# A change to a kernel

A Trainium2 kernel in Tile. Each change is traced through the code before it is run; then its result is given, and at the end why.

## The inputs

From the reference program:

~~~python
D_MODEL = 1024
BATCH = 1
SEQ = 256
DEPTH = 2
N_A_LAYERS = DEPTH // 2
N_B_LAYERS = DEPTH - N_A_LAYERS
N_DENSE_LAYERS = (DEPTH + 1) // 2
N_MOE_LAYERS = DEPTH // 2
SB_HEADS = 16
SB_HEAD_DIM = D_MODEL // SB_HEADS
DIFF_HEADS = 8
DIFF_HEAD_DIM = D_MODEL // (2 * DIFF_HEADS)
DIFF_V_DIM = 2 * DIFF_HEAD_DIM
LAMBDA_INIT_STD = 0.1
ROPE_THETA = 500000.0
ROPE_DIM = DIFF_HEAD_DIM // 4
D_FF_DENSE = 2816
N_EXPERTS = 8
TOP_K = 2
D_FF_EXPERT = 3584
BLOCK = 128
RMS_EPS = 1e-5
kernel_name = "yoco_stickbreaking_diffattn_moe_trunk"
_drawn_inputs = setup_inputs
def setup_inputs(seed: int = 0) -> dict:
    key = jax.random.key(seed)
    ks = jax.random.split(key, 24)
    f32 = jnp.float32
    D = D_MODEL
    def w(k, shape, fan_in):
        return jax.random.normal(k, shape, f32) * (fan_in ** -0.5)
    def gain(k, shape):
        return 1.0 + 0.02 * jax.random.normal(k, shape, f32)
    kv_width = 2 * DIFF_HEADS * DIFF_HEAD_DIM + DIFF_HEADS * DIFF_V_DIM
    return {
        "x": jax.random.normal(ks[0], (BATCH, SEQ, D), f32),
        "sb_norm_g": gain(ks[1], (N_A_LAYERS, D)),
        "sb_w_qkv": w(ks[2], (N_A_LAYERS, D, 3 * SB_HEADS * SB_HEAD_DIM), D),
        "sb_w_o": w(ks[3], (N_A_LAYERS, SB_HEADS * SB_HEAD_DIM, D), SB_HEADS * SB_HEAD_DIM),
        "kv_norm_g": gain(ks[4], (D,)),
        "diff_w_kv": w(ks[5], (D, kv_width), D),
        "diff_norm_g": gain(ks[6], (N_B_LAYERS, D)),
        "diff_w_q": w(ks[7], (N_B_LAYERS, D, 2 * DIFF_HEADS * DIFF_HEAD_DIM), D),
        "diff_lambda_q1": LAMBDA_INIT_STD * jax.random.normal(ks[8], (N_B_LAYERS, DIFF_HEAD_DIM), f32),
        "diff_lambda_k1": LAMBDA_INIT_STD * jax.random.normal(ks[9], (N_B_LAYERS, DIFF_HEAD_DIM), f32),
        "diff_lambda_q2": LAMBDA_INIT_STD * jax.random.normal(ks[10], (N_B_LAYERS, DIFF_HEAD_DIM), f32),
        "diff_lambda_k2": LAMBDA_INIT_STD * jax.random.normal(ks[11], (N_B_LAYERS, DIFF_HEAD_DIM), f32),
        "diff_subln_g": gain(ks[12], (N_B_LAYERS, DIFF_V_DIM)),
        "diff_w_o": w(ks[13], (N_B_LAYERS, DIFF_HEADS * DIFF_V_DIM, D), DIFF_HEADS * DIFF_V_DIM),
        "ffn_norm_g": gain(ks[14], (DEPTH, D)),
        "dense_w_gate_up": w(ks[15], (N_DENSE_LAYERS, D, 2 * D_FF_DENSE), D),
        "dense_w_down": w(ks[16], (N_DENSE_LAYERS, D_FF_DENSE, D), D_FF_DENSE),
        "moe_w_router": w(ks[17], (N_MOE_LAYERS, D, N_EXPERTS), D),
        "moe_w_gate_up": w(ks[18], (N_MOE_LAYERS, N_EXPERTS, D, 2 * D_FF_EXPERT), D),
        "moe_w_down": w(ks[19], (N_MOE_LAYERS, N_EXPERTS, D_FF_EXPERT, D), D_FF_EXPERT),
        "final_norm_g": gain(ks[20], (D,)),
    }
def setup_inputs(seed=0):
    import zlib
    import numpy as np
    out = dict(_drawn_inputs(seed))
    spreads = {}
    factors = {'diff_norm_g': 2.787,
     'diff_lambda_k1': 8.0,
     'diff_lambda_q2': 8.0,
     'final_norm_g': 8.721,
     'diff_subln_g': 3.769}
    for name, (base, spread) in spreads.items():
        noise = np.random.default_rng([zlib.crc32(name.encode()), seed]).standard_normal(out[name].shape)
        drawn = base * np.exp(spread * noise) if base else spread * noise
        out[name] = __import__('jax').numpy.asarray(drawn.astype(out[name].dtype))
    for name, factor in factors.items():
        out[name] = (out[name] * factor).astype(out[name].dtype)
    return out
~~~

## The kernel

This version passes the check below.

~~~python
import math
from contextlib import ExitStack
import numpy as np
import concourse.bass as bass
import concourse.tile as tile
from concourse import mybir
from concourse._compat import with_exitstack
F32 = mybir.dt.float32
F32R = mybir.dt.float32r
I32 = mybir.dt.int32
AF = mybir.ActivationFunctionType
ALU = mybir.AluOpType
AX = mybir.AxisListType
PSUM = bass.MemoryType.PSUM
D = 1024
S = 256
FF = 2816
NE = 8
FE = 3584
EPS = 1e-5
LAMBDA_INIT = 0.8 - 0.6 * math.exp(-0.3)
BIG = 2.0 ** 100
RAW_BUFS = 9
SPLIT_BUFS = 4
_WIDTHS = [("ident", 128), ("mask_a", 128), ("mask_b", 128), ("neg_tri", 128), ("neg_one", 128), ("one", 128),
           ("before", 128), ("slots", 256), ("cos", 32), ("sin", 32), ("less", 64)]
_COLS, _at = {}, 0
for _n, _w in _WIDTHS:
    _COLS[_n] = (_at, _w)
    _at += _w
N_CONST = _at
def make_consts():
    c = np.zeros((128, N_CONST), np.float32)
    def put(name, a):
        lo, w = _COLS[name]
        c[:, lo:lo + w] = np.broadcast_to(a, (128, w))
    i = np.arange(128)
    put("ident", np.eye(128))
    put("mask_a", np.where(i[:, None] < i[None, :], 0.0, -BIG))
    put("mask_b", np.where(i[None, :] <= i[:, None], 0.0, -BIG))
    put("neg_tri", np.where(i[:, None] >= i[None, :], -1.0, 0.0))
    put("neg_one", -1.0)
    put("one", 1.0)
    put("before", i[:, None] < i[None, :])
    put("slots", np.arange(256)[None, :])
    inv = np.float32(500000.0) ** (-np.arange(0, 16, 2, dtype=np.float32) / np.float32(16))
    ang = np.arange(S, dtype=np.float32)[:, None] * inv[None, :].astype(np.float32)
    cos, sin = np.cos(ang), np.sin(ang)
    put("cos", np.concatenate([cos, cos], 1).reshape(2, 128, 16).transpose(1, 0, 2).reshape(128, 32))
    put("sin", np.concatenate([-sin, sin], 1).reshape(2, 128, 16).transpose(1, 0, 2).reshape(128, 32))
    e = np.arange(NE)
    put("less", (e[None, :] < e[:, None]).reshape(1, 64))
    return c
class Clockwork:
    def __init__(self):
        self.now, self.n, self.due = 0, 0, []
    def later(self, steps, fn, *a):
        self.at(self.now + steps, fn, *a)
    def at(self, step, fn, *a):
        self.due.append((step, self.n, fn, a))
        self.n += 1
    def tick(self):
        self.now += 1
        ready = sorted(x[:2] + (k,) for k, x in enumerate(self.due) if x[0] <= self.now)
        for _, n, _ in ready:
            k = next(k for k, x in enumerate(self.due) if x[1] == n)
            _, _, fn, a = self.due.pop(k)
            fn(*a)
    def flush(self):
        while self.due:
            self.tick()
class Stream:
    def __init__(self, nc, raws, parts, items):
        self.nc, self.raws, self.parts, self.items = nc, raws, parts, items
        self.raw, self.split = {}, {}
        self.loaded = self.done = self.used = 0
    def start(self, n=RAW_BUFS):
        while self.loaded < min(n, len(self.items)):
            self._load()
    def _load(self):
        if self.loaded < len(self.items):
            ap = self.items[self.loaded][0]
            t = self.raws.tile([128, ap.shape[1], ap.shape[2]], F32, name="raw")
            self.nc.sync.dma_start(t, ap)
            self.raw[self.loaded] = t
            self.loaded += 1
    def _split(self):
        i, half = divmod(self.done, 2)
        t, by_column = self.raw[i], self.items[i][1]
        a, b = t.shape[1], t.shape[2]
        if by_column:
            b //= 2
            src = t[:, :, half * b:(half + 1) * b]
        else:
            a //= 2
            src = t[:, half * a:(half + 1) * a]
        hi = self.parts.tile([128, a, b], F32R, name="w_hi")
        lo = self.parts.tile([128, a, b], F32R, name="w_lo")
        self.nc.scalar.copy(hi, src)
        self.nc.vector.tensor_tensor(lo, src, hi.bitcast(F32), op=ALU.subtract)
        self.split[self.done] = (hi, lo)
        self.done += 1
        if half:
            del self.raw[i]
            self._load()
    def next(self, ahead=SPLIT_BUFS - 1):
        while self.done < min(self.used + 1 + ahead, 2 * len(self.items)):
            self._split()
        self.used += 1
        return self.split.pop(self.used - 1)
@with_exitstack
def trunk(ctx: ExitStack, tc: tile.TileContext, a, cst, out, dbg=None):
    nc = tc.nc
    dbg = dbg or {}
    ctx.enter_context(tc.manual_schedule())
    consts = ctx.enter_context(tc.tile_pool(name="consts", bufs=1))
    raws = ctx.enter_context(tc.tile_pool(name="raws", bufs=RAW_BUFS))
    parts = ctx.enter_context(tc.tile_pool(name="parts", bufs=SPLIT_BUFS))
    work = Clockwork()
    def up(w, col, width=512):
        v = w[:, col:col + width].rearrange("(c p) f -> p c f", p=128)
        n = 2048 // width
        return [(v[:, k:k + n], False) for k in range(0, 8, n)]
    def down(w, row, rows, by_column):
        v = w[row:row + rows].rearrange("(c p) f -> p c f", p=128)
        if by_column and rows == 512:
            return [(v[:, :, n * 512:(n + 1) * 512], False) for n in range(2)]
        return [(v[:, k:k + 2], by_column) for k in range(0, rows // 128, 2)]
    wqkv, wo_a = a["sb_w_qkv"][0], a["sb_w_o"][0]
    wkv, wq, wo_b = a["diff_w_kv"], a["diff_w_q"][0], a["diff_w_o"][0]
    wgu, wd = a["dense_w_gate_up"][0], a["dense_w_down"][0]
    egu, ed = a["moe_w_gate_up"][0], a["moe_w_down"][0]
    f_chunks = [(f, min(512, FF - f)) for f in range(0, FF, 512)]
    def o_loads(w):
        v = w.rearrange("(c p) f -> p c f", p=128)
        return [(v[:, 4 * k:4 * k + 4, n * 512:(n + 1) * 512], False) for k in range(2) for n in range(2)]
    items = []
    for part, g in ((0, 0), (1, 0), (0, 1), (1, 1), (2, 0), (2, 1)):
        items += up(wqkv, part * D + g * 512)
    items += o_loads(wo_a)
    for k in range(len(f_chunks) + 1):
        if k < len(f_chunks):
            f, n = f_chunks[k]
            items += up(wgu, f, n) + up(wgu, FF + f, n)
        if k:
            items += down(wd, *f_chunks[k - 1], True)
    for g in range(2):
        items += up(wq, g * 512) + up(wkv, g * 512)
    for g in range(2):
        items += up(wkv, D + g * 512)
    items += o_loads(wo_b)
    def moe_items():
        r = []
        order = [(e, f) for e in range(NE) for f in range(0, FE, 512)]
        for k in range(len(order) + 1):
            if k < len(order):
                e, f = order[k]
                r += up(egu[e], f) + up(egu[e], FE + f)
            if k:
                e, f = order[k - 1]
                r += down(ed[e], f, 512, False)
        return r
    items += moe_items()
    h = consts.tile([128, 2, D], F32)
    C = consts.tile([128, N_CONST], F32)
    grow = consts.tile([64, 128], F32)
    grow0 = consts.tile([32, 128], F32)
    ident_r = consts.tile([128, 128], F32R)
    mask_ra = consts.tile([128, 256], F32R)
    mask_rb = consts.tile([128, 256], F32R)
    gcol = consts.tile([128, 64], F32)
    half_neg = consts.tile([128, 16], F32)
    lam_in = consts.tile([128, 4, 64], F32)
    wr = consts.tile([128, 8, NE], F32)
    pos = consts.tile([128, 2, NE], F32)
    rg = consts.tile([128, 2, NE, 2], F32)
    most_i = consts.tile([128, 1], I32)
    def const(name):
        lo, w = _COLS[name]
        return C[:, lo:lo + w]
    ident = const("ident")
    nc.vector.memset(grow, 0.0)
    nc.vector.memset(grow0, 0.0)
    nc.vector.memset(half_neg, -0.5)
    x_in = a["x"][0].rearrange("(t p) d -> p t d", p=128)
    W = Stream(nc, raws, parts, items)
    gains = [a["sb_norm_g"][0], a["ffn_norm_g"][0], a["kv_norm_g"], a["diff_norm_g"][0]]
    nc.scalar.dma_start(grow0[0:8], gains[0].rearrange("(c p) -> c p", p=128))
    nc.sync.dma_start(h[:, :, :512], x_in[:, :, :512])
    nc.scalar.dma_start(ident, cst[:, :128])
    W.start(1)
    nc.sync.dma_start(h[:, :, 512:], x_in[:, :, 512:])
    W.start(2)
    for k in range(1, 4):
        nc.scalar.dma_start(grow[8 * k:8 * k + 8], gains[k].rearrange("(c p) -> c p", p=128))
    nc.scalar.dma_start(grow[32:33], a["diff_subln_g"])
    W.start(3)
    nc.sync.dma_start(C[:, 128:], cst[:, 128:])
    W.start()
    nc.scalar.preload_act_table_set("natural_log_exp_and_others")
    for k, n in enumerate(["q1", "k1", "q2", "k2"]):
        nc.gpsimd.dma_start(lam_in[:, k], a[f"diff_lambda_{n}"].to_broadcast([128, 64]))
    nc.gpsimd.dma_start(wr, a["moe_w_router"][0].rearrange("(c p) e -> p c e", p=128))
    def late_consts():
        p = zt()
        nc.tensor.transpose(p[:, :64], grow, ident[:64, :64])
        nc.vector.tensor_copy(gcol[:, 8:], p[:, 8:64])
        nc.scalar.copy(ident_r, ident)
        for k in range(2):
            nc.scalar.copy(mask_ra[:, k * 128:(k + 1) * 128], const("mask_a"))
            nc.scalar.copy(mask_rb[:, k * 128:(k + 1) * 128], const("mask_b"))
    rms = ctx.enter_context(tc.tile_pool(name="rms", bufs=2))
    def rsqrt(dst, ss, n, width):
        m = rms.tile([128, 16], F32, name="ms")
        nc.vector.tensor_scalar(m[:, :n], ss, 1.0 / width, EPS, op0=ALU.mult, op1=ALU.add)
        nc.gpsimd.tensor_tensor(dst, m[:, :n], half_neg[:, :n], op=ALU.pow)
    def row_scale(r, rq=None):
        ss = rms.tile([128, 2, 2], F32, name="ss")
        for n in range(2):
            squares(ss, n)
        finish_scale(ss, r, rq)
    def squares(ss, n):
        for t in range(2):
            sq = rms.tile([128, 512], F32, name="sq", bufs=1)
            nc.scalar.activation(sq, h[:, t, n * 512:(n + 1) * 512], AF.Square, accum_out=ss[:, n, t:t + 1])
    def finish_scale(ss, r, rq=None):
        nc.vector.tensor_tensor(ss[:, 0], ss[:, 0], ss[:, 1], op=ALU.add)
        rsqrt(r, ss[:, 0], 2, D)
        if rq is not None:
            nc.vector.tensor_scalar(rq, r, 0.125, None, op0=ALU.mult)
    def new_r():
        return rms.tile([128, 2], F32, name="r"), rms.tile([128, 2], F32, name="rq")
    mm = ctx.enter_context(tc.tile_pool(name="mm", bufs=4, space=PSUM))
    zp = ctx.enter_context(tc.tile_pool(name="z", bufs=2, space=PSUM))
    op = ctx.enter_context(tc.tile_pool(name="o", bufs=1, space=PSUM))
    def zt():
        return zp.tile([128, 512], F32, name="z")
    def mt():
        return mm.tile([128, 512], F32, name="mm")
    def mm3(p, xh, xl, wh, wl, start, stop):
        nc.tensor.matmul(p, xh, wh, start=start, stop=False)
        nc.tensor.matmul(p, xh, wl, start=False, stop=False)
        nc.tensor.matmul(p, xl, wh, start=False, stop=stop)
    def split_t(ps, src, dsts, c0, scale):
        p = ps()
        pv = p.rearrange("p (c n) -> p c n", c=2)
        for c in range(2):
            for t in range(2):
                nc.tensor.transpose(pv[:, c, t * 128:(t + 1) * 128], src(t, c), ident)
        for hi, lo, g in dsts:
            if g is None:
                nc.scalar.copy(hi[:, c0:c0 + 2], pv)
                nc.vector.tensor_tensor(lo[:, c0:c0 + 2], pv, hi[:, c0:c0 + 2].bitcast(F32), op=ALU.subtract)
                continue
            for c in range(2):
                col = gcol[:, g + scale * c:g + scale * c + 1]
                nc.scalar.activation(hi[:, c0 + c], pv[:, c], AF.Copy, scale=col)
                nc.vector.scalar_tensor_tensor(lo[:, c0 + c], pv[:, c], col, hi[:, c0 + c].bitcast(F32),
                                               op0=ALU.mult, op1=ALU.subtract)
    def to_t(nat, dst, t):
        p = mt().rearrange("p (c n) -> p c n", c=4)
        for c in range(4):
            nc.tensor.transpose(p[:, c], nat[:, t, c * 128:(c + 1) * 128], ident)
        if t:
            nc.vector.tensor_copy(dst[:, :, t * 128:(t + 1) * 128], p)
        else:
            nc.scalar.copy(dst[:, :, t * 128:(t + 1) * 128], p)
    def project(mm, xh, xl, width=512, nsub=4):
        ps = [mm.tile([128, 512], F32, name="mm") for _ in range(2)]
        a_n = 8 // nsub
        for s in range(nsub):
            wh, wl = W.next()
            for t in range(2):
                for k in range(a_n):
                    c = a_n * s + k
                    mm3(ps[t][:, :width], xh[:, c, t * 128:(t + 1) * 128], xl[:, c, t * 128:(t + 1) * 128],
                        wh[:, k], wl[:, k], c == 0, c == 7)
                work.tick()
        return ps
    def transpose_h(ps, dsts, half):
        for q in range(2):
            transpose_q(ps, dsts, 2 * half + q)
    def transpose_q(ps, dsts, q):
        c0 = 2 * q
        split_t(ps, lambda t, c: h[:, t, (c0 + c) * 128:(c0 + c + 1) * 128],
                [(hi, lo, g + c0) for hi, lo, g in dsts], c0, 1)
    def transpose_later(dsts, half):
        for q in range(2):
            work.later(2 + q, transpose_q, zt, dsts, 2 * half + q)
    def out_project(mm, oh, ol, before_last, between):
        ps = {(n, t): mm.tile([128, 512], F32, name="mm") for n in range(2) for t in range(2)}
        for k in range(2):
            if k:
                before_last()
            for n in range(2):
                for s in range(2):
                    wh, wl = W.next()
                    for t in range(2):
                        for j in range(2):
                            c = 4 * k + 2 * s + j
                            mm3(ps[n, t], oh[:, c, t * 128:(t + 1) * 128], ol[:, c, t * 128:(t + 1) * 128],
                                wh[:, j], wl[:, j], c == 0, c == 7)
                        work.tick()
                if k:
                    for t in range(2):
                        hs = h[:, t, n * 512:(n + 1) * 512]
                        nc.vector.tensor_tensor(hs, ps[n, t], hs, op=ALU.add)
                    between(n)
    xtp = ctx.enter_context(tc.tile_pool(name="xt", bufs=2))
    def new_xt():
        return (xtp.tile([128, 8, S], F32R, name="x_hi"), xtp.tile([128, 8, S], F32R, name="x_lo"))
    with ExitStack() as st:
        qk = st.enter_context(tc.tile_pool(name="qk_a", bufs=2))
        sc = st.enter_context(tc.tile_pool(name="sc_a", bufs=2))
        p = zt()
        nc.tensor.transpose(p[:, :32], grow0, ident[:32, :32])
        nc.vector.tensor_copy(gcol[:, :8], p[:, :8])
        xh, xl = new_xt()
        transpose_h(zt, [(xh, xl, 0)], 0)
        for q in range(2):
            work.later(1 + q, transpose_q, zt, [(xh, xl, 0)], 2 + q)
        r, rq = new_r()
        work.later(4, row_scale, r, rq)
        work.later(6, late_consts)
        oh, ol = new_xt()
        def to_heads(ps, scale, eng, dst):
            nat = qk.tile([128, 2, 512], F32, name="nat", bufs=1)
            for t in range(2):
                if eng == "act":
                    nc.scalar.activation(nat[:, t], ps[t], AF.Copy, scale=scale[:, t:t + 1])
                else:
                    nc.vector.tensor_scalar(nat[:, t], ps[t], scale[:, t:t + 1], None, op0=ALU.mult)
            for t in range(2):
                work.later(2 + t, to_t, nat, dst, t)
        def sb_heads(g, qT, kT, v, first, pace, from_values):
            ws, zs, sps = {}, {}, {}
            ob = {}
            def scores(i):
                pr, r0 = i // 2, 64 * (i % 2)
                z = zs[i] = zt()
                q_, k_ = qT[r0:r0 + 64, pr], kT[r0:r0 + 64, pr]
                nc.tensor.matmul(z.rearrange("p (a b) -> p a b", b=256)[:, :, :128], k_[:, :128],
                                 q_.rearrange("p (a b) -> p a b", b=128), start=True, stop=False,
                                 skip_group_check=True)
                nc.tensor.matmul(z[:, 128:256], k_[:, 128:], q_[:, 128:], start=False, stop=False,
                                 skip_group_check=True)
                nc.tensor.matmul(z[:, :256], ident_r, mask_ra, start=False, stop=False, skip_group_check=True)
                e = sc.tile([128, 384], F32, name="e")
                nc.scalar.activation(e, z[:, :384], AF.Abs)
                nc.scalar.activation(e, e, AF.Exp, scale=-1.0)
                nc.scalar.activation(e, e, AF.Ln, bias=1.0)
                sp = sps[i] = sc.tile([128, 384], F32, name="sp")
                nc.vector.scalar_tensor_tensor(sp, z[:, :384], 0.0, e, op0=ALU.max, op1=ALU.add)
            def weights(i):
                z, sp = zs.pop(i), sps.pop(i)
                nc.tensor.matmul(z[:, :384], const("neg_tri"), sp, start=False, stop=False, skip_group_check=True)
                nc.tensor.matmul(z[:, 256:384], const("neg_one"), sp[:, 128:256], start=False, stop=True,
                                 skip_group_check=True)
                w = ws[i] = qk.tile([128, 384], F32, name="w", bufs=11)
                nc.scalar.activation(w, z[:, :384], AF.Exp)
            def values(i):
                w = ws.pop(i)
                if i == 0:
                    ob[0] = op.tile([128, 512], F32, name="o0")
                    ob[1] = op.tile([128, 512], F32, name="o1")
                c = slice(i * 64, (i + 1) * 64)
                nc.tensor.matmul(ob[0][:, c], w[:, :128], v[:, 0, c], start=i == 0, stop=i == 7,
                                 skip_group_check=True)
                nc.tensor.matmul(ob[1][:, c], w[:, 256:384], v[:, 0, c], start=i == 0, stop=False,
                                 skip_group_check=True)
                nc.tensor.matmul(ob[1][:, c], w[:, 128:256], v[:, 1, c], start=False, stop=i == 7,
                                 skip_group_check=True)
            def finish():
                nat = qk.tile([128, 2, 512], F32, name="nat", bufs=1)
                nc.scalar.copy(nat[:, 0], ob[0])
                nc.vector.tensor_copy(nat[:, 1], ob[1])
                def turn(q):
                    split_t(zt if g else mt, lambda t, c: nat[:, t, (2 * q + c) * 128:(2 * q + c + 1) * 128],
                            [(oh, ol, None)], 4 * g + 2 * q, 0)
                for q in range(2):
                    work.later(1 + q, turn, q)
            for i in range(8):
                k = int(pace * i)
                work.at(first + k, scores, i)
                work.at(first + k + 2, weights, i)
                last = max(first + k + 5, from_values + i // 2)
                work.at(last, values, i)
            work.at(last + 1, finish)
        base = work.now
        vs = [qk.tile([128, 2, 512], F32, name="v") for _ in range(2)]
        for g in range(2):
            qT = qk.tile([128, 4, S], F32, name="qT")
            kT = qk.tile([128, 4, S], F32, name="kT")
            to_heads(project(mm, xh, xl), rq, "act", qT)
            to_heads(project(mm, xh, xl), r, "dve", kT)
            sb_heads(g, qT, kT, vs[g], base + 20 + 16 * g, 2 - 0.25 * g, base + 41 + 8 * g)
        for v in vs:
            ps = project(mm, xh, xl)
            nc.scalar.activation(v[:, 0], ps[0], AF.Copy, scale=r[:, 0:1])
            nc.vector.tensor_scalar(v[:, 1], ps[1], r[:, 1:2], None, op0=ALU.mult)
        x2 = new_xt()
        out_project(mm, oh, ol, work.flush, lambda n: transpose_later([x2 + (8,)], n))
        xh, xl = x2
        nc.scalar.preload_act_table(AF.Silu)
    if "h1" in dbg:
        nc.sync.dma_start(dbg["h1"].rearrange("(t p) d -> p t d", p=128), h)
    with ExitStack() as st:
        fb = st.enter_context(tc.tile_pool(name="f_sb", bufs=2))
        r, _ = new_r()
        work.later(5, row_scale, r)
        hts = {}
        def dense_down(k, after):
            ht, hl = hts.pop(k)
            n_c = f_chunks[k][1] // 128
            for n in range(2):
                ps = [mm.tile([128, 512], F32, name="mm") for _ in range(2)]
                for s in range(n_c // 2):
                    wh, wl = W.next()
                    for t in range(2):
                        for j in range(2):
                            c = 2 * s + j
                            mm3(ps[t], ht[:, c, t * 128:(t + 1) * 128], hl[:, c, t * 128:(t + 1) * 128],
                                wh[:, j], wl[:, j], c == 0, c == n_c - 1)
                        work.tick()
                for t in range(2):
                    hs = h[:, t, n * 512:(n + 1) * 512]
                    nc.vector.tensor_tensor(hs, ps[t], hs, op=ALU.add)
                after(n)
        def turn_f(sg, ht, hl, q):
            split_t(zt, lambda t, c: sg[:, t, (2 * q + c) * 128:(2 * q + c + 1) * 128],
                    [(ht, hl, None)], 2 * q, 0)
        n_f = len(f_chunks)
        xk, xq = new_xt(), None
        for k in range(n_f + 1):
            if k < n_f:
                n = f_chunks[k][1]
                nsub = 4 if n == 512 else 2
                pg = project(mm, xh, xl, n, nsub)
                sg = fb.tile([128, 2, 512], F32, name="sg")
                for t in range(2):
                    nc.scalar.activation(sg[:, t, :n], pg[t][:, :n], AF.Silu, scale=r[:, t:t + 1])
                pu = project(mm, xh, xl, n, nsub)
                for t in range(2):
                    nc.vector.scalar_tensor_tensor(sg[:, t, :n], pu[t][:, :n], r[:, t:t + 1], sg[:, t, :n],
                                                   op0=ALU.mult, op1=ALU.mult)
                ht = fb.tile([128, 4, S], F32R, name="ht_hi")
                hl = fb.tile([128, 4, S], F32R, name="ht_lo")
                hts[k] = (ht, hl)
                for q in range(n // 256):
                    work.later(2 + q, turn_f, sg, ht, hl, q)
            else:
                xq = new_xt()
                nc.scalar.preload_act_table(AF.Exp)
            if k:
                last = k == n_f
                dense_down(k - 1, (lambda n: transpose_later([xq + (24,), xk + (16,)], n)) if last
                           else (lambda n: None))
    if "h2" in dbg:
        nc.sync.dma_start(dbg["h2"].rearrange("(t p) d -> p t d", p=128), h)
    with ExitStack() as st:
        qk = st.enter_context(tc.tile_pool(name="qk_b", bufs=2))
        sc = st.enter_context(tc.tile_pool(name="sc_b", bufs=2))
        r, rq = new_r()
        work.later(5, row_scale, r, rq)
        lam = sc.tile([128, 4], F32, name="lam", bufs=1)
        ls = sc.tile([128, 64], F32, name="ls", bufs=1)
        for k in range(2):
            nc.vector.scalar_tensor_tensor(ls, lam_in[:, 2 * k], 1.0, lam_in[:, 2 * k + 1], op0=ALU.mult,
                                           op1=ALU.mult, accum_out=lam[:, k:k + 1])
        nc.scalar.activation(lam[:, :2], lam[:, :2], AF.Exp)
        nc.vector.tensor_tensor(lam[:, 2:3], lam[:, 1:2], lam[:, 0:1], op=ALU.subtract)
        nc.vector.tensor_scalar(lam[:, 3:4], lam[:, 2:3], -LAMBDA_INIT, None, op0=ALU.add)
        neg_lam = lam[:, 3:4]
        oT = []
        cos4 = const("cos").rearrange("p (t o n) -> p t o n", t=2, o=1)
        sin4 = const("sin").rearrange("p (t o n) -> p t o n", t=2, o=1)
        def to_rotary(ps, scale, dst):
            nat = qk.tile([128, 2, 512], F32, name="nat", bufs=1)
            nc.scalar.activation(nat[:, 0], ps[0], AF.Copy, scale=scale[:, 0:1])
            nc.vector.tensor_scalar(nat[:, 1], ps[1], scale[:, 1:2], None, op0=ALU.mult)
            x4 = nat.rearrange("p t (n d) -> p t n d", d=64)
            rot = sc.tile([128, 2, 8, 16], F32, name="rot", bufs=1)
            nc.vector.tensor_tensor(rot[:, :, :, :8], x4[:, :, :, 8:16],
                                    sin4[:, :, :, :8].to_broadcast([128, 2, 8, 8]), op=ALU.mult)
            nc.vector.tensor_tensor(rot[:, :, :, 8:], x4[:, :, :, :8],
                                    sin4[:, :, :, 8:].to_broadcast([128, 2, 8, 8]), op=ALU.mult)
            nc.vector.tensor_tensor(x4[:, :, :, :16], x4[:, :, :, :16],
                                    cos4.to_broadcast([128, 2, 8, 16]), op=ALU.mult)
            nc.vector.tensor_tensor(x4[:, :, :, :16], x4[:, :, :, :16], rot, op=ALU.add)
            for t in range(2):
                work.later(3 + t, to_t, nat, dst, t)
        tiles = (slice(0, 128), slice(128, 384))
        def diff_heads(g, qT, kT, v, first, pace, from_values):
            es, zs, ws, ob, wts = {}, {}, {}, {}, {}
            def scores(i, j):
                if j == 0:
                    es[i] = ([sc.tile([128, 384], F32, name=f"e{k}", bufs=4 - 2 * k) for k in range(2)],
                             sc.tile([128, 4], F32, name="m"), sc.tile([128, 4], F32, name="s"))
                e, m, s = es[i]
                z = zt()
                q_, k_ = qT[64 * j:64 * j + 64, i], kT[64 * j:64 * j + 64, i]
                nc.tensor.matmul(z[:, :128], q_[:, :128], k_[:, :128], start=True, stop=False, skip_group_check=True)
                nc.tensor.matmul(z[:, 128:384], q_[:, 128:], k_, start=False, stop=False, skip_group_check=True)
                nc.tensor.matmul(z.rearrange("p (a b) -> p a b", b=256)[:, :, :128], ident_r,
                                 mask_rb.rearrange("p (a b) -> p a b", a=2), start=False, stop=True,
                                 skip_group_check=True)
                zs[i, j] = z
            def exps(i, j):
                e, m, s = es[i]
                z = zs.pop((i, j))
                for t in range(2):
                    nc.vector.tensor_reduce(m[:, 2 * j + t:2 * j + t + 1], z[:, tiles[t]], axis=AX.X,
                                            op=ALU.max, negate=True)
                    nc.scalar.activation(e[j][:, tiles[t]], z[:, tiles[t]], AF.Exp,
                                         bias=m[:, 2 * j + t:2 * j + t + 1], accum_out=s[:, 2 * j + t:2 * j + t + 1])
            def weights(i):
                e, _, s = es.pop(i)
                c = sc.tile([128, 4], F32, name="c")
                nc.vector.reciprocal(c, s)
                nc.vector.tensor_scalar(c[:, 2:], c[:, 2:], neg_lam, None, op0=ALU.mult)
                for t in range(2):
                    e0, e1 = e[0][:, tiles[t]], e[1][:, tiles[t]]
                    nc.vector.tensor_scalar(e1, e1, c[:, 2 + t:3 + t], None, op0=ALU.mult)
                    nc.vector.scalar_tensor_tensor(e0, e0, c[:, t:t + 1], e1, op0=ALU.mult, op1=ALU.add)
                ws[i] = e[0]
            def turn(i):
                w = ws.pop(i)
                z = zt() if g else mt()
                for c in range(3):
                    nc.tensor.transpose(z[:, c * 128:(c + 1) * 128], w[:, c * 128:(c + 1) * 128], ident)
                wt = wts[i] = qk.tile([128, 384], F32, name="wt", bufs=7)
                nc.scalar.copy(wt, z[:, :384])
            def values(i):
                w = wts.pop(i)
                if i == 0:
                    ob[0] = op.tile([128, 512], F32, name="o0")
                    ob[1] = op.tile([128, 512], F32, name="o1")
                c = slice(i * 128, (i + 1) * 128)
                nc.tensor.matmul(ob[0][:, c], w[:, :128], v[:, 0, c], start=i == 0, stop=i == 3,
                                 skip_group_check=True)
                nc.tensor.matmul(ob[1][:, c], w[:, 128:256], v[:, 0, c], start=i == 0, stop=False,
                                 skip_group_check=True)
                nc.tensor.matmul(ob[1][:, c], w[:, 256:384], v[:, 1, c], start=False, stop=i == 3,
                                 skip_group_check=True)
            def finish():
                nat = qk.tile([128, 2, 512], F32, name="nat", bufs=1)
                ro = sc.tile([128, 8], F32, name="ro")
                for t in range(2):
                    sq = rms.tile([128, 512], F32, name="sq", bufs=1)
                    ss = sc.tile([128, 4], F32, name="oss")
                    nc.scalar.activation(sq, ob[t], AF.Square)
                    nc.vector.tensor_reduce(ss, sq.rearrange("p (i d) -> p i d", d=128), axis=AX.X, op=ALU.add)
                    rsqrt(ro[:, 4 * t:4 * t + 4], ss, 4, 128)
                def scaled():
                    nc.vector.tensor_scalar(ro, ro, 1.0 - LAMBDA_INIT, None, op0=ALU.mult)
                    for t in range(2):
                        nc.vector.tensor_tensor(nat[:, t].rearrange("p (i d) -> p i d", d=128),
                                                ob[t].rearrange("p (i d) -> p i d", d=128),
                                                ro[:, 4 * t:4 * t + 4, None].to_broadcast([128, 4, 128]), op=ALU.mult)
                work.later(2, scaled)
                def turn_o(q):
                    split_t(zt if g else mt, lambda t, c: nat[:, t, (2 * q + c) * 128:(2 * q + c + 1) * 128],
                            [(oT[0], oT[1], 32)], 4 * g + 2 * q, 0)
                for q in range(2):
                    work.later(4 + q, turn_o, q)
            for i in range(4):
                k = int(pace * i)
                for j in range(2):
                    work.at(first + k + j, scores, i, j)
                    work.at(first + k + j + 1, exps, i, j)
                work.at(first + k + 4, weights, i)
                work.at(first + k + 6, turn, i)
                last = max(first + k + 8, from_values + i // 2)
                work.at(last, values, i)
            work.at(last + 1, finish)
        base = work.now
        vs = [qk.tile([128, 2, 512], F32, name="v") for _ in range(2)]
        for g in range(2):
            qT = qk.tile([128, 4, S], F32, name="qT")
            kT = qk.tile([128, 4, S], F32, name="kT")
            to_rotary(project(mm, *xq), rq, qT)
            if g:
                oT.extend(new_xt())
            to_rotary(project(mm, *xk), r, kT)
            diff_heads(g, qT, kT, vs[g], base + 24 + 14 * g, 3.5 - g, base + 42 + 8 * g)
        for v in vs:
            ps = project(mm, *xk)
            nc.scalar.activation(v[:, 0], ps[0], AF.Copy, scale=r[:, 0:1])
            nc.vector.tensor_scalar(v[:, 1], ps[1], r[:, 1:2], None, op0=ALU.mult)
        gn = qk.tile([128, 2, 512], F32, name="qT")
        nc.gpsimd.dma_start(gn.rearrange("p n d -> p (n d)"), a["ffn_norm_g"][1:2].to_broadcast([128, D]))
        hg = []
        ss = rms.tile([128, 2, 2], F32, name="ss")
        hgs = {}
        pls = []
        def norm_half(n):
            if not pls:
                pls.append(op.tile([128, 512], F32, name="o0"))
            hgs[n] = qk.tile([128, 2, 512], F32, name="kT")
            for t in range(2):
                nc.vector.tensor_tensor(hgs[n][:, t], h[:, t, n * 512:(n + 1) * 512], gn[:, n], op=ALU.mult)
            squares(ss, n)
        def logits_half(n):
            xt = qk.tile([128, 2, 4, 128], F32, name="v")
            for t in range(2):
                p = zt().rearrange("p (c n) -> p c n", c=4)
                for c in range(4):
                    nc.tensor.transpose(p[:, c], hgs[n][:, t, c * 128:(c + 1) * 128], ident)
                if t:
                    nc.vector.tensor_copy(xt[:, t], p)
                else:
                    nc.scalar.copy(xt[:, t], p)
            for t in range(2):
                for c in range(4):
                    nc.tensor.matmul(pls[0][:, 8 * t:8 * t + 8], xt[:, t, c], wr[:, 4 * n + c],
                                     start=n == 0 and t == 0 and c == 0, stop=n == 1 and c == 3,
                                     skip_group_check=True)
        def split_half(n):
            if not hg:
                hg.extend(x.rearrange("p c k -> p (c k)").rearrange("p (t d) -> p t d", t=2) for x in new_xt())
            hg_hi, hg_lo = hg
            for t in range(2):
                cols = slice(n * 512, (n + 1) * 512)
                nc.scalar.copy(hg_hi[:, t, cols], hgs[n][:, t])
                nc.vector.tensor_tensor(hg_lo[:, t, cols], hgs[n][:, t], hg_hi[:, t, cols].bitcast(F32),
                                        op=ALU.subtract)
        def after_o(n):
            if n == 0:
                work.later(1, norm_half, 0)
                work.later(3, logits_half, 0)
                work.later(3, split_half, 0)
            else:
                norm_half(1)
        out_project(mm, *oT, work.flush, after_o)
        work.flush()
        logits_half(1)
        r, _ = new_r()
        finish_scale(ss, r)
        lg = sc.tile([128, 2, NE], F32, name="lg", bufs=1)
        for t in range(2):
            nc.vector.tensor_scalar(lg[:, t], pls[0][:, 8 * t:8 * t + 8], r[:, t:t + 1], None, op0=ALU.mult)
        li = lg[:, :, :, None].to_broadcast([128, 2, NE, NE])
        lj = lg[:, :, None, :].to_broadcast([128, 2, NE, NE])
        gtr = sc.tile([128, 2, NE, NE], F32, name="gtr", bufs=1)
        eqr = sc.tile([128, 2, NE, NE], F32, name="eqr", bufs=1)
        less = const("less").rearrange("p (o i j) -> p o i j", o=1, i=NE).to_broadcast([128, 2, NE, NE])
        nc.vector.tensor_tensor(eqr, lj, li, op=ALU.is_equal)
        nc.vector.tensor_tensor(eqr, eqr, less, op=ALU.mult)
        nc.vector.tensor_tensor(gtr, lj, li, op=ALU.is_gt)
        nc.vector.tensor_tensor(gtr, gtr, eqr, op=ALU.add)
        rank = sc.tile([128, 2, NE], F32, name="rank", bufs=1)
        nc.vector.tensor_reduce(rank, gtr, axis=AX.X, op=ALU.add)
        sel = sc.tile([128, 2, NE], F32, name="sel", bufs=1)
        nc.vector.tensor_scalar(sel, rank, 2.0, None, op0=ALU.is_lt)
        pc = op.tile([128, 512], F32, name="o1")
        for t in range(2):
            o = pc[:, 8 * t:8 * t + 8]
            nc.tensor.matmul(o, const("before"), sel[:, t], start=t == 0, stop=not t, skip_group_check=True)
        nc.tensor.matmul(pc[:, 8:16], const("one"), sel[:, 0], start=False, stop=True, skip_group_check=True)
        for t in range(2):
            nc.tensor.matmul(pc[:, 16:24], const("one"), sel[:, t], start=False, stop=bool(t), skip_group_check=True)
        sel2 = sel.rearrange("p t e -> p (t e)")
        pos2 = pos.rearrange("p t e -> p (t e)")
        nc.vector.scalar_tensor_tensor(pos2, pc[:, :16], 1.0, sel2, op0=ALU.add, op1=ALU.mult)
        nc.vector.tensor_scalar(pos2, pos2, -1.0, None, op0=ALU.add)
        def gates():
            most = sc.tile([128, 1], F32, name="most", bufs=1)
            nc.vector.tensor_reduce(most, pc[:, 16:24], axis=AX.X, op=ALU.max)
            nc.vector.tensor_copy(most_i, most)
            top = sc.tile([128, 2], F32, name="top", bufs=1)
            tot = sc.tile([128, 2], F32, name="tot", bufs=1)
            nc.vector.tensor_reduce(top, lg, axis=AX.X, op=ALU.max, negate=True)
            for t in range(2):
                nc.scalar.activation(lg[:, t], lg[:, t], AF.Exp, bias=top[:, t:t + 1])
            nc.scalar.preload_act_table(AF.Silu)
            nc.vector.tensor_tensor(lg, lg, sel, op=ALU.mult)
            nc.vector.tensor_reduce(tot, lg, axis=AX.X, op=ALU.add)
            nc.vector.reciprocal(tot, tot)
            for t in range(2):
                nc.vector.tensor_copy(rg[:, t, :, 0], r[:, t:t + 1].to_broadcast([128, NE]))
                nc.vector.tensor_scalar(rg[:, t, :, 1], lg[:, t], tot[:, t:t + 1], None, op0=ALU.mult)
        split_half(1)
        hg_hi, hg_lo = hg
        gates()
    if "h3" in dbg:
        nc.sync.dma_start(dbg["h3"].rearrange("(t p) d -> p t d", p=128), h)
    eb = ctx.enter_context(tc.tile_pool(name="expert", bufs=2))
    x_all = [x.rearrange("p c (e n) -> p e c n", e=2) for x in new_xt()]
    def gt():
        return zt()
    def tt():
        return mm.tile([128, 512], F32, name="mm")
    gf = eb.tile([128, D], F32, name="gf", bufs=1)
    nc.gpsimd.dma_start(gf, a["final_norm_g"].rearrange("(o d) -> o d", o=1).to_broadcast([128, D]))
    def experts(slot0, W, tick_hook=None):
        chunks = [(e, f) for e in range(NE) for f in range(0, FE, 512)]
        per = FE // 512
        xs, acc, hts = {}, {}, {}
        def choose(e):
            x = xs[e] = {}
            x["s"] = eb.tile([128, 2, 128], F32R, name="pick")
            x["st"] = eb.tile([128, 2, 128], F32R, name="pick_t")
            x["hi"], x["lo"] = (v[:, e % 2] for v in x_all)
            x["rg"] = eb.tile([128, 2], F32, name="rge")
            slots = const("slots")[:, slot0:slot0 + 128]
            for t in range(2):
                nc.vector.tensor_scalar(x["s"][:, t], slots, pos[:, t, e:e + 1], None, op0=ALU.is_equal)
        def gather(e, q):
            x = xs[e]
            p = gt().rearrange("p (c n) -> p c n", c=4)
            n = 0
            for c in range(4):
                col = slice((4 * q + c) * 128, (4 * q + c + 1) * 128)
                for src in (hg_hi, hg_lo):
                    for t in range(2):
                        nc.tensor.matmul(p[:, c], src[:, t, col], x["s"][:, t], start=n == 0, stop=n % 4 == 3,
                                         skip_group_check=True)
                        n += 1
            hi, lo = x["hi"][:, 4 * q:4 * q + 4], x["lo"][:, 4 * q:4 * q + 4]
            nc.scalar.copy(hi, p)
            nc.vector.tensor_tensor(lo, p, hi.bitcast(F32), op=ALU.subtract)
        def slot_scales(e):
            x = xs[e]
            p = gt()
            s = x["s"].bitcast(F32)
            for t in range(2):
                nc.tensor.matmul(p[:, :2], s[:, t], rg[:, t, e], start=t == 0, stop=bool(t), skip_group_check=True)
            for t in range(2):
                nc.tensor.transpose(p[:, 128 * (t + 1):128 * (t + 2)], s[:, t], ident)
            nc.vector.tensor_copy(x["rg"], p[:, :2])
            nc.scalar.copy(x["st"], p[:, 128:384].rearrange("p (t n) -> p t n", t=2))
        def half_project(x):
            p = mm.tile([128, 512], F32, name="mm")
            for s in range(4):
                wh, wl = W.next()
                for k in range(2):
                    c = 2 * s + k
                    mm3(p, x["hi"][:, c], x["lo"][:, c], wh[:, k], wl[:, k], c == 0, c == 7)
                work.tick()
            return p
        def turn(k, hh):
            p = tt().rearrange("p (c n) -> p c n", c=4)
            for c in range(4):
                nc.tensor.transpose(p[:, c], hh[:, c * 128:(c + 1) * 128], ident)
            hi = eb.tile([128, 4, 128], F32R, name="he_hi")
            lo = eb.tile([128, 4, 128], F32R, name="he_lo")
            hts[k] = (hi, lo)
            nc.scalar.copy(hi, p)
            nc.vector.tensor_tensor(lo, p, hi.bitcast(F32), op=ALU.subtract)
        def expert_down(k):
            e, f = chunks[k]
            if f == 0:
                acc[e] = [op.tile([128, 512], F32, name=f"o{n}") for n in range(2)]
            hi, lo = hts.pop(k)
            for j in range(4):
                wh, wl = W.next()
                for n in range(2):
                    cols = slice(n * 512, (n + 1) * 512)
                    mm3(acc[e][n], hi[:, j], lo[:, j], wh[:, 0, cols], wl[:, 0, cols], f == 0 and j == 0,
                        f == FE - 512 and j == 3)
                work.tick()
        def give_back(e):
            x, ps = xs.pop(e), acc.pop(e)
            yh = eb.tile([128, D], F32R, name="ye_hi", bufs=1)
            yl = eb.tile([128, D], F32R, name="ye_lo", bufs=1)
            gate = x["rg"][:, 1:2]
            for n in range(2):
                cols = slice(n * 512, (n + 1) * 512)
                nc.scalar.activation(yh[:, cols], ps[n], AF.Copy, scale=gate)
                nc.vector.scalar_tensor_tensor(yl[:, cols], ps[n], gate, yh[:, cols].bitcast(F32), op0=ALU.mult,
                                               op1=ALU.subtract)
            def put(n, t):
                cols = slice(n * 512, (n + 1) * 512)
                p = gt()
                nc.tensor.matmul(p, x["st"][:, t], yh[:, cols], start=True, stop=False)
                nc.tensor.matmul(p, x["st"][:, t], yl[:, cols], start=False, stop=True)
                nc.vector.tensor_tensor(h[:, t, cols], p, h[:, t, cols], op=ALU.add)
            for n in range(2):
                for t in range(2):
                    work.later(2 + 2 * n + t, put, n, t)
        def prepare(e, at):
            work.later(at, choose, e)
            work.later(at + 1, gather, e, 0)
            work.later(at + 3, gather, e, 1)
            work.later(at + 5, slot_scales, e)
        choose(0)
        gather(0, 0)
        gather(0, 1)
        slot_scales(0)
        for k in range(len(chunks) + 1):
            if k < len(chunks):
                e, f = chunks[k]
                x = xs[e]
                if f == 512 * (per - 2) and e + 1 < NE:
                    prepare(e + 1, 1)
                pg = half_project(x)
                sg = eb.tile([128, 512], F32, name="sge")
                nc.scalar.activation(sg, pg, AF.Silu, scale=x["rg"][:, 0:1])
                pu = half_project(x)
                nc.vector.scalar_tensor_tensor(sg, pu, x["rg"][:, 0:1], sg, op0=ALU.mult, op1=ALU.mult)
                work.later(3, turn, k, sg)
            else:
                work.tick()
            if k:
                expert_down(k - 1)
                if chunks[k - 1][1] == FE - 512:
                    give_back(chunks[k - 1][0])
        work.flush()
    experts(0, W)
    if "h4" in dbg:
        nc.sync.dma_start(dbg["h4"].rearrange("(t p) d -> p t d", p=128), h)
    n_most = nc.values_load(most_i[0:1, 0:1], min_val=0, max_val=S)
    with tc.If(n_most > 128):
        again = Stream(nc, raws, parts, moe_items())
        again.start()
        experts(128, again)
    r, _ = new_r()
    row_scale(r)
    for t in range(2):
        nc.vector.scalar_tensor_tensor(h[:, t], h[:, t], r[:, t:t + 1], gf, op0=ALU.mult, op1=ALU.mult)
        nc.sync.dma_start(out[0, t * 128:(t + 1) * 128], h[:, t])
_INS = ["x", "sb_norm_g", "sb_w_qkv", "sb_w_o", "kv_norm_g", "diff_w_kv", "diff_norm_g", "diff_w_q",
        "diff_lambda_q1", "diff_lambda_k1", "diff_lambda_q2", "diff_lambda_k2", "diff_subln_g", "diff_w_o",
        "ffn_norm_g", "dense_w_gate_up", "dense_w_down", "moe_w_router", "moe_w_gate_up", "moe_w_down",
        "final_norm_g"]
def kernel(**inputs):
    import concourse.bacc as bacc
    from concourse.bass_utils import run_bass_kernel_spmd
    nc = bacc.Bacc("TRN2", target_bir_lowering=False, num_devices=1)
    arrays = {f"in_{n}": np.ascontiguousarray(inputs[n]) for n in _INS}
    arrays["in_consts"] = make_consts()
    aps = {k: nc.dram_tensor(k, v.shape, mybir.dt.from_np(v.dtype), kind="ExternalInput").ap()
           for k, v in arrays.items()}
    out = nc.dram_tensor("out", (1, S, D), F32, kind="ExternalOutput").ap()
    with tile.TileContext(nc) as tc:
        trunk(tc, {n: aps[f"in_{n}"] for n in _INS}, aps["in_consts"], out)
    r = run_bass_kernel_spmd(nc, [arrays], core_ids=[0])
    return r.results[0]["out"]
~~~

## The check

Each version is built for the chip and then run in the instruction-level simulator with its race detector on. The run must end, and the outputs must be finite and agree with the reference within bounds. A version can fail by a data race, a semaphore race, a deadlock, NaN or inf, wrong values, a read of memory that it has not written, or a refusal by the build. The simulator fills memory that was never written with NaN and refuses most reads of bytes that still belong to an earlier tile. Tile gives a tile its slot at its first write; tiles of one tag take their slots in the order in which the code first writes them, while other ready work may be reordered; a deadlock over slots is found when the kernel is built.

## Change 1, to the kernel above

~~~diff
--- before.py
+++ after.py
@@ -130,7 +130,7 @@
     wkv, wq, wo_b = a["diff_w_kv"], a["diff_w_q"][0], a["diff_w_o"][0]
     wgu, wd = a["dense_w_gate_up"][0], a["dense_w_down"][0]
     egu, ed = a["moe_w_gate_up"][0], a["moe_w_down"][0]
-    f_chunks = [(f, min(512, FF - f)) for f in range(0, FF, 512)]
+    f_chunks = [(0, 512), (512, 256)] + [(f, 512) for f in range(768, FF, 512)]
     def o_loads(w):
         v = w.rearrange("(c p) f -> p c f", p=128)
         return [(v[:, 4 * k:4 * k + 4, n * 512:(n + 1) * 512], False) for k in range(2) for n in range(2)]
@@ -214,11 +214,8 @@
         m = rms.tile([128, 16], F32, name="ms")
         nc.vector.tensor_scalar(m[:, :n], ss, 1.0 / width, EPS, op0=ALU.mult, op1=ALU.add)
         nc.gpsimd.tensor_tensor(dst, m[:, :n], half_neg[:, :n], op=ALU.pow)
-    def row_scale(r, rq=None):
-        ss = rms.tile([128, 2, 2], F32, name="ss")
-        for n in range(2):
-            squares(ss, n)
-        finish_scale(ss, r, rq)
+    def new_ss():
+        return rms.tile([128, 2, 2], F32, name="ss")
     def squares(ss, n):
         for t in range(2):
             sq = rms.tile([128, 512], F32, name="sq", bufs=1)
@@ -320,7 +317,10 @@
         for q in range(2):
             work.later(1 + q, transpose_q, zt, [(xh, xl, 0)], 2 + q)
         r, rq = new_r()
-        work.later(4, row_scale, r, rq)
+        ss = new_ss()
+        work.later(3, squares, ss, 0)
+        work.later(4, squares, ss, 1)
+        work.later(5, finish_scale, ss, r, rq)
         work.later(6, late_consts)
         oh, ol = new_xt()
         def to_heads(ps, scale, eng, dst):
@@ -399,7 +399,11 @@
             nc.scalar.activation(v[:, 0], ps[0], AF.Copy, scale=r[:, 0:1])
             nc.vector.tensor_scalar(v[:, 1], ps[1], r[:, 1:2], None, op0=ALU.mult)
         x2 = new_xt()
-        out_project(mm, oh, ol, work.flush, lambda n: transpose_later([x2 + (8,)], n))
+        ss = new_ss()
+        def after_a(n):
+            transpose_later([x2 + (8,)], n)
+            work.later(4, squares, ss, n)
+        out_project(mm, oh, ol, work.flush, after_a)
         xh, xl = x2
         nc.scalar.preload_act_table(AF.Silu)
     if "h1" in dbg:
@@ -407,7 +411,7 @@
     with ExitStack() as st:
         fb = st.enter_context(tc.tile_pool(name="f_sb", bufs=2))
         r, _ = new_r()
-        work.later(5, row_scale, r)
+        work.later(6, finish_scale, ss, r)
         hts = {}
         def dense_down(k, after):
             ht, hl = hts.pop(k)
@@ -430,7 +434,11 @@
             split_t(zt, lambda t, c: sg[:, t, (2 * q + c) * 128:(2 * q + c + 1) * 128],
                     [(ht, hl, None)], 2 * q, 0)
         n_f = len(f_chunks)
-        xk, xq = new_xt(), None
+        xk, xq = new_xt(), []
+        ss_b = new_ss()
+        def after_f(n):
+            transpose_later([tuple(xq) + (24,)], n)
+            work.later(4, squares, ss_b, n)
         for k in range(n_f + 1):
             if k < n_f:
                 n = f_chunks[k][1]
@@ -449,27 +457,30 @@
                 for q in range(n // 256):
                     work.later(2 + q, turn_f, sg, ht, hl, q)
             else:
-                xq = new_xt()
+                xq.extend(new_xt())
                 nc.scalar.preload_act_table(AF.Exp)
             if k:
                 last = k == n_f
-                dense_down(k - 1, (lambda n: transpose_later([xq + (24,), xk + (16,)], n)) if last
-                           else (lambda n: None))
+                dense_down(k - 1, after_f if last else lambda n: None)
     if "h2" in dbg:
         nc.sync.dma_start(dbg["h2"].rearrange("(t p) d -> p t d", p=128), h)
     with ExitStack() as st:
         qk = st.enter_context(tc.tile_pool(name="qk_b", bufs=2))
         sc = st.enter_context(tc.tile_pool(name="sc_b", bufs=2))
         r, rq = new_r()
-        work.later(5, row_scale, r, rq)
+        work.later(6, finish_scale, ss_b, r, rq)
+        for q in range(4):
+            work.later(4 + q, transpose_q, zt, [xk + (16,)], q)
         lam = sc.tile([128, 4], F32, name="lam", bufs=1)
         ls = sc.tile([128, 64], F32, name="ls", bufs=1)
-        for k in range(2):
-            nc.vector.scalar_tensor_tensor(ls, lam_in[:, 2 * k], 1.0, lam_in[:, 2 * k + 1], op0=ALU.mult,
-                                           op1=ALU.mult, accum_out=lam[:, k:k + 1])
-        nc.scalar.activation(lam[:, :2], lam[:, :2], AF.Exp)
-        nc.vector.tensor_tensor(lam[:, 2:3], lam[:, 1:2], lam[:, 0:1], op=ALU.subtract)
-        nc.vector.tensor_scalar(lam[:, 3:4], lam[:, 2:3], -LAMBDA_INIT, None, op0=ALU.add)
+        def lambdas():
+            for k in range(2):
+                nc.vector.scalar_tensor_tensor(ls, lam_in[:, 2 * k], 1.0, lam_in[:, 2 * k + 1], op0=ALU.mult,
+                                               op1=ALU.mult, accum_out=lam[:, k:k + 1])
+            nc.scalar.activation(lam[:, :2], lam[:, :2], AF.Exp)
+            nc.vector.tensor_tensor(lam[:, 2:3], lam[:, 1:2], lam[:, 0:1], op=ALU.subtract)
+            nc.vector.tensor_scalar(lam[:, 3:4], lam[:, 2:3], -LAMBDA_INIT, None, op0=ALU.add)
+        work.later(12, lambdas)
         neg_lam = lam[:, 3:4]
         oT = []
         cos4 = const("cos").rearrange("p (t o n) -> p t o n", t=2, o=1)
@@ -815,7 +826,10 @@
         again.start()
         experts(128, again)
     r, _ = new_r()
-    row_scale(r)
+    ss = new_ss()
+    for n in range(2):
+        squares(ss, n)
+    finish_scale(ss, r)
     for t in range(2):
         nc.vector.scalar_tensor_tensor(h[:, t], h[:, t], r[:, t:t + 1], gf, op0=ALU.mult, op1=ALU.mult)
         nc.sync.dma_start(out[0, t * 128:(t + 1) * 128], h[:, t])
~~~

### Trace

1. The diff, hunk by hunk.
 - `f_chunks`: the 256-wide chunk moves from last to second. It touches `items`, the tags `raw`, `w_hi`, `w_lo`, `sg`, `ht_hi`, `ht_lo`, and the loop over `k`.
 - `row_scale` is removed and `new_ss` added (tag `ss`, two slots).
 - Stage A: `squares` at ticks 3 and 4, `finish_scale` at 5.
 - `after_a`: transposes of `x2`, then `squares(ss, n)` four ticks later. The dense stage calls `finish_scale` at 6.
 - `xq` becomes a list. `after_f` transposes only into `xq` and squares into `ss_b`.
 - Stage B: `finish_scale` at 6, transposes into `xk` at 4 to 7, `lambdas` at 12.
 - Tail: explicit `new_ss`, `squares`, `finish_scale`.

2. Chunk list. `range(768, 2816, 512)` gives 768, 1280, 1792, 2304, and 2304+512 = 2816. With (0,512) and (512,256) that covers 0..2815 once: six chunks, so `n_f` is 6 as before.

3. Do the loads still match the consumption?
 - Trip k=0: `up(wgu,0,512)` gives n=4, two items [128,4,512], so four halves of [128,2,512]. `project` with `nsub=4` takes four, `a_n=2`.
 - Trip k=1: width 256 gives n=8, one item [128,8,256], two halves [128,4,256]. `nsub=2` takes two, `a_n=4`, and `wh[:, k]` is [128,256], matching `ps[t][:, :256]`.
 - Then `down(wd, 0, 512, True)` gives two items, one per n, halves [128,2,512]. `dense_down(0)` has `n_c=4` and takes two per n.
 - Trip k=2: `down(wd, 512, 256, True)` gives one item [128,2,1024] split by column into [128,2,512] halves. `dense_down(1)` has `n_c=2`, takes one per n, and starts and stops at c 0 and 1.
 - Trip k=6: `down` at rows 2304..2815, four halves.
 Every half holds 1024 elements per partition, so slot sizes are unchanged.

4. Is each `ht` written before its `dense_down`? `work.tick()` sits inside the loop over t, so a 512 project ticks 8 times, a 256 project 4, a 512 down 8, a 256 down 4.
 - Chunk 0's turns at 2 and 3 fall inside the 4 ticks of chunk 1's gate project.
 - Chunk 1's single turn at 2 falls inside `dense_down(0)`. It reads only `sg` columns 0..255, which were written, and writes `hl`/`ht` c 0 and 1, the only ones `dense_down(1)` reads.
 - Chunk 2's turns at 2 and 3 fall inside `dense_down(1)`, 4 ticks.
 - Chunk 5's turns fall inside `dense_down(4)`, before `dense_down(5)`, which has no project in front.
 At most chunks k-1 and k are live in `ht_hi`, against two slots, so there is no stall over slots.

5. Stage A scale. `squares(ss,0)` at 3 writes `ss[:,0,0:2]`, `squares(ss,1)` at 4 writes `ss[:,1,0:2]`, and `finish_scale` at 5 reads all four columns and writes `r` and `rq`. The first read of `rq` is `to_heads` after the first project, that is after tick 8. All written in time.

6. Does `after_a` use the right `ss`? It is a closure over the variable of `trunk`, which is rebound later by `ss = rms.tile(...)` in B. `after_a` runs inside `out_project`, when `ss` is still the new dense tile, and `work.later` binds the object then. `finish` in `diff_heads` assigns its own local `ss`. In B, `norm_half` reads `ss` before the tail rebinds it. No mix-up.

7. Dense scale timing. In `out_project` each n has 4 ticks. `after_a(0)` follows the h add of half 0, and `squares(ss,0)` falls on the fourth tick of half 1, reading finished columns 0..511. `after_a(1)` sets transposes at 2 and 3 and squares at 4; no tick lies between it and `work.later(6, finish_scale, ss, r)`. So finish comes at 6 after both squares, while `sg` reads `r` after tick 8. Chunks c 4 and 5 of `x2` are needed after tick 4, and they are written at 2. h is next changed in `dense_down(0)`, later in program order, and Tile orders that write behind the reads.
 The pools opened in stage A close with these calls pending, but they use `h`, `x2`, `rms` and `z`, all held by `ctx`.

8. `after_f` in `dense_down(5)`: 4 ticks per n. Transposes q 0 and 1 come at 2 and 3 of half 1, and `squares(ss_b,0)` at 4, before half 1's add. After half 1, q 2 and 3 come at 2 and 3 of B's first project and squares at 4. `finish_scale` at 6 precedes `to_rotary`'s read of `rq` after 8. `xq.extend(new_xt())` runs before `dense_down(5)`, so `tuple(xq) + (24,)` has three members and `*xq` two.

9. Slots of `x_hi` and `x_lo`, two each. Is there a cycle, with `xk` now written late? At the last down, `oh` was last read in `out_project` and `x2` in chunk 5's up project, so both slots are free. `xq` is written first and `xk` from base+4. `oT` is first written by group 0's `turn_o`, not before about base+48, and it needs the slot of `xq`, whose last read is the project over base+16..24. That read is earlier in program order on TensorE, so no cycle arises.

10. Is `xk` complete before it is read? The q writes fall at base+4, 5, 6, 7, each covering c 2q and 2q+1. The first `project(mm, *xk)` begins after tick base+8. Its source `h` is not written until B's `out_project`; its gain columns 16..23 were filled by `late_consts` from `kv_norm_g`. Complete. The `z` tiles are taken and emptied within each call; the first B scores hold one only from base+24.

11. `lambdas` at base+12. `neg_lam = lam[:, 3:4]` is only an access pattern made earlier. The reader is `weights(0)` at base+24+4 = 28, after the write at 12. `lam` and `ls` keep their tags and one slot each. Operands are all SBUF, as before the move, and Exp on [128,2] is legal for ScalarE. The function sees `lam`, `ls` and `lam_in`, none of which is rebound.

12. Activation tables. `squares(1)` follows `preload_act_table(AF.Silu)` or the Exp preload. The Trainium skill says that a function missing from the active set gives wrong results without a fault, and that a compiler pass puts in the loads needed. Here a Square already ran after these same preloads at tick 5, and on the page's ULP table square sits among the cheap exact functions; how this builder treats the preload is not printed. No new function meets a new set.

13. Removed name and remaining tags. `row_scale` had four callers, and the diff replaces all four. `ss` tiles are first written in the order A, dense, `ss_b`, router, tail, each finished before the second next one. `sq` has one slot, with ScalarE as its writer in queue order. The tail's squares follow the last h updates of the experts.

14. Numerics. Reordering the chunks changes only the fp32 order of additions into h. The gains applied and the sums of squares are the same values as before.

15. Weighing. No step produced a fault. The riskiest new access is the first read of `xk` by `project(mm, *xk)`, closed by `work.later(4 + q, transpose_q, zt, [xk + (16,)], q)` ending at 7 against a read after 8; next comes `ss_b`, closed by squares at 4 and finish at 6. The forecast is that the version should pass.

Verdict before the run: it passes the check (chance of passing: 93 in 100).

### Result

The version passed the check.

## Why change 1 passed

A near version read memory that it had not written, or went out of bounds:

~~~text
RuntimeError: Attempt to read data for sbuf tensor x_hi_971 (id: 166) accessed memory that's potentially conflicting with
  - x_hi_140 (line 308, id: 29)
~~~

From that version to this one:

~~~diff
--- before.py
+++ after.py
@@ -131,5 +131,5 @@
     wgu, wd = a["dense_w_gate_up"][0], a["dense_w_down"][0]
     egu, ed = a["moe_w_gate_up"][0], a["moe_w_down"][0]
-    f_chunks = [(0, 256)] + [(f, 512) for f in range(256, FF, 512)]
+    f_chunks = [(0, 512), (512, 256)] + [(f, 512) for f in range(768, FF, 512)]
     def o_loads(w):
         v = w.rearrange("(c p) f -> p c f", p=128)
~~~

The place that could most easily break is the first dense project, because the second half of `x2` is still being written when it starts. `after_a(1)` calls `transpose_later`, whose `work.later(2 + q, ...)` writes c 4 and 5 at tick 2 and c 6 and 7 at tick 3.

With `(0, 512)` first, `nsub` is 4 and `a_n` is 2. c 4 and 5 are read after tick 4, and c 6 and 7 after tick 6.

In the near version the first chunk is 256 wide, so `nsub` is 2 and `a_n` is 4. Its second sub-step starts after tick 2 and its t=0 matmuls read c 4 to 7. c 6 and 7 then still hold the slot's earlier bytes. The message names `x_hi_971` against `x_hi_140`: likely `x2` and the stage A `xh`, as tag `x_hi` has two slots and `x2` is third in it.

The same order would also read `r` in the Silu after tick 4, before `finish_scale` at 6; the run stopped earlier, so that is not run. Here `sg` reads `r` after tick 8.

The deciding rule is from the code: a call deferred through `work` is emitted only at its tick, so its write must precede the reader in program order. The message confirms it.

On a chip. No chip run of this version is shown, and a pass in the simulator leaves that open.

The trace in hindsight. The forecast was right. Step 7 decided it, with the order of the `x2` writes and of `finish_scale` against the first project: "needed after tick 4, and they are written at 2". It counted c 4 and 5 only; c 6 and 7, the chunks the near version read too early, are written at 3 and read after 6. Step 4 had the needed count, 4 ticks for a 256 project, but applied it only to `ht`. Step 15 ranked `xk` riskiest; the near run shows the first dense project was tighter. The pass does not settle step 12's doubt about the preloads.

To carry over. When a change reorders chunks of unequal width in a loop that drives deferred writes by ticks, recount, for the first chunk, the tick at which each column group and scale is written and the tick at which it is read.
